# A change to a kernel

A Trainium2 kernel in raw Bass. Each change is traced through the code before it is run; then its result is given, and at the end why.

## The inputs

From the reference program:

~~~python
D_MODEL = 1024
BATCH = 1
SEQ = 256
DEPTH = 2
ROPE_THETA = 10000.0
EPS = 1e-6
LN_EPS = 1e-5
MLA_H = 8
MLA_NOPE = 64
MLA_ROPE = 32
MLA_V = 64
Q_LORA = 256
KV_LORA = 128
ATTN_BLOCK = 128
GDN_H = 4
GDN_DK = 128
GDN_DV = 128
CONV_W = 4
GDN_CHUNK = 64
ML_H = 4
ML_DK = 64
ML_DV = 128
ML_CHUNK = 64
SWA_H = 8
SWA_KV = 2
SWA_D = 64
WINDOW = 128
N_EXPERTS = 64
N_GROUPS = 8
TOPK_GROUPS = 4
TOP_K = 8
D_EXPERT = 256
D_SHARED = 256
ROUTED_SCALE = 2.5
DISPATCH_BLOCK = 128
DN_ALPHA = (2 * DEPTH) ** 0.25
DN_BETA = (8 * DEPTH) ** -0.25
EV_SIZES = (Q_LORA, KV_LORA + MLA_ROPE, GDN_H * GDN_DK, GDN_H * GDN_DK, GDN_H * GDN_DV, GDN_H, GDN_H, GDN_H * GDN_DV)
OD_SIZES = (ML_H * ML_DK, ML_H * ML_DK, ML_H * ML_DV, ML_H, ML_H, ML_H * ML_DV, SWA_H * SWA_D, SWA_KV * SWA_D, SWA_KV * SWA_D)
EV_IN = sum(EV_SIZES)
OD_IN = sum(OD_SIZES)
EV_MIX = MLA_H * MLA_V + GDN_H * GDN_DV
OD_MIX = ML_H * ML_DV + SWA_H * SWA_D
kernel_name = "hybrid_mla_gdn_mlstm_swa_moe_deepnorm"
~~~

The reference program's inputs, by name, type and shape:

~~~text
x: float32 [1, 256, 1024]
positions: int32 [1, 256]
ev_w_in: float32 [1, 1024, 2472]
mla_q_norm: float32 [1, 256]
mla_w_qb: float32 [1, 256, 768]
mla_kv_norm: float32 [1, 128]
mla_w_kvb: float32 [1, 128, 1024]
gdn_conv: float32 [1, 4, 1536]
gdn_a_log: float32 [1, 4]
gdn_dt_bias: float32 [1, 4]
gdn_norm: float32 [1, 128]
ev_w_out: float32 [1, 1024, 1024]
od_w_in: float32 [1, 1024, 2312]
mlstm_b_i: float32 [1, 4]
mlstm_b_f: float32 [1, 4]
mlstm_norm: float32 [1, 512]
swa_sinks: float32 [1, 8]
od_w_out: float32 [1, 1024, 1024]
ln1_g: float32 [2, 1024]
ln1_b: float32 [2, 1024]
router_w: float32 [2, 1024, 64]
router_b: float32 [2, 64]
moe_w_gate: float32 [2, 64, 1024, 256]
moe_w_up: float32 [2, 64, 1024, 256]
moe_w_down: float32 [2, 64, 256, 1024]
shared_w_gate: float32 [2, 1024, 256]
shared_w_up: float32 [2, 1024, 256]
shared_w_down: float32 [2, 256, 1024]
ln2_g: float32 [2, 1024]
ln2_b: float32 [2, 1024]
~~~

## The kernel

This version passes the check below. Parts that the changes do not touch are left out, as marked.

~~~python
from contextlib import ExitStack
import numpy as np
import concourse.bass as bass
from concourse import mybir
F32 = mybir.dt.float32
BF16 = mybir.dt.bfloat16
F32R = mybir.dt.float32r
I32 = mybir.dt.int32
ALU = mybir.AluOpType
ACT = mybir.ActivationFunctionType
AX = mybir.AxisListType
P = 128
D = 1024
S = 256
NT = S // P
KD = D // P
# ... lines 17 to 22 left out
FE = 256
KF = FE // P
# ... lines 25 to 28 left out
RESID_OFFSET = 221120
SHARED_OFFSET = 204736
# ... lines 31 to 49 left out
def named(**parts):
    return type("Parts", (), parts)
# ... lines 52 to 66 left out
def zeroed(nc, made):
    numbers = sorted(sem.num for sem in made.values())
    first = numbers[0]
    for i, n in enumerate(numbers):
        if i + 1 == len(numbers) or numbers[i + 1] != n + 1:
            nc.gpsimd.sem_clear(range(first, n + 1))
            first = numbers[i + 1] if i + 1 < len(numbers) else 0
# ... lines 74 to 80 left out
def over(ap, axis, n):
# ... lines 82 to 84 left out
    return v.to_broadcast(shape)
def persistent(ctx, nc):
# ... lines 87 to 89 left out
    k.x = sb("x_tokens", [P, NT, D])
# ... lines 91 to 93 left out
    k.w_down_both = sb("w_down_ring", [P, 4, KF, D])
    k.w_down = [k.w_down_both[:, i] for i in range(4)]
    k.ln = sb("ln_gain_bias", [P, 2, D])
# ... lines 97 to 119 left out
    k.over_dram = nc.dram_tensor("overflow_table", [MAX_OVER, 4], I32, kind="Internal").ap()
# ... lines 121 to 135 left out
    step = Chain(pool, s.constants)
# ... lines 137 to 141 left out
    step(nc.gpsimd.affine_select(out=k.ident[:], in_=k.ident[:], pattern=[[-1, P]],
                                 compare_op=ALU.not_equal, fill=1.0, base=0, channel_multiplier=1))
    step(nc.gpsimd.tensor_copy(k.ident_bf[:], k.ident[:]))
    step(nc.gpsimd.affine_select(out=k.before_bf[:], in_=k.ones_bf[:], pattern=[[1, P]],
                                 compare_op=ALU.is_gt, fill=0.0, base=0, channel_multiplier=-1))
    step(nc.gpsimd.affine_select(out=k.earlier8[:], in_=k.earlier8[:], pattern=[[1, GROUPS], [-1, GROUPS]],
                                 compare_op=ALU.is_gt, fill=0.0, base=0, channel_multiplier=0))
    step(nc.gpsimd.affine_select(out=k.upto[:], in_=k.ones[:], pattern=[[1, P]],
                                 compare_op=ALU.is_ge, fill=0.0, base=0, channel_multiplier=-1))
    step(nc.gpsimd.affine_select(out=k.no_later[:, P:2 * P], in_=k.no_later[:, P:2 * P], pattern=[[-1, P]],
                                 compare_op=ALU.is_ge, fill=NEG, base=0, channel_multiplier=1))
    step(nc.gpsimd.affine_select(out=k.no_later_T[:], in_=k.no_later_T[:], pattern=[[1, P]],
                                 compare_op=ALU.is_ge, fill=NEG, base=0, channel_multiplier=-1))
    step(nc.gpsimd.affine_select(out=k.off_strict[:], in_=k.off_strict[:], pattern=[[-1, P]],
                                 compare_op=ALU.is_gt, fill=-NEG, base=0, channel_multiplier=1))
    step(nc.gpsimd.affine_select(out=k.block8[:], in_=k.block8[:], pattern=[[-8, P // 8], [0, 8]],
                                 compare_op=ALU.is_ge, fill=0.0, base=0, channel_multiplier=1))
    step(nc.gpsimd.affine_select(out=k.block8[:], in_=k.block8[:], pattern=[[8, P // 8], [0, 8]],
                                 compare_op=ALU.is_ge, fill=0.0, base=7, channel_multiplier=-1))
    step(nc.gpsimd.affine_select(out=k.slot_group[:], in_=k.slot_group[:], pattern=[[-CAPACITY, 2 * NT]],
                                 compare_op=ALU.is_ge, fill=0.0, base=0, channel_multiplier=1))
    step(nc.gpsimd.affine_select(out=k.slot_group[:], in_=k.slot_group[:], pattern=[[CAPACITY, 2 * NT]],
                                 compare_op=ALU.is_ge, fill=0.0, base=CAPACITY - 1, channel_multiplier=-1))
    step(nc.gpsimd.tensor_tensor(k.own_tile[:], k.slot_group[:, 0:NT], k.slot_group[:, NT:], ALU.add))
def residual(nc, k, w, t, half):
    cols = slice(half * BANK, (half + 1) * BANK)
    return nc.vector.scalar_tensor_tensor(w.resid[:, t, cols], k.x[:, t, cols], ALPHA, k.psum[:, 2 * t + half, :],
                                          ALU.mult, ALU.add)
def statistics(nc, dve, step, w, t, half):
    return nc.vector.bn_stats(w.bn[:, t, half, :], w.resid[:, t, half * BANK:(half + 1) * BANK])
def gain_centred(nc, k, w, t, centre, op):
    return nc.vector.scalar_tensor_tensor(w.resid[:, t, :], w.resid[:, t, :], centre, k.ln[:, 0, :], op, ALU.mult)
def scale_shifted(nc, k, w, t):
    return nc.vector.scalar_tensor_tensor(k.x[:, t, :], w.resid[:, t, :], w.rstd[:, t:t + 1], k.ln[:, 1, :], ALU.mult, ALU.add)
def layer_norm_tiles(sb, resid):
    return dict(resid=resid, bn=sb("bn", [P, NT, 2, 6]), meanvar=sb("meanvar", [P, NT, 2]),
# ... lines 178 to 184 stand in the diff
            "match match_bf quad_gates slot_gates gates_read silu h up gather_a gather_b xsel_a xsel_b turned turned_sb "
            "gates matchT match_turned high_a high_b low_a low_b "
            "down_a down_b combined "
            "y_ready variance root resid1 centred1 act_ln normed stored eps")
def load_up(sp, k, d, layer, slot, pair, which, sem):
    sp.dma_start(k.w_up[slot][:].rearrange("p a k f -> p (a k f)").unsqueeze(1).unsqueeze(1),
                 d.moe_up[layer, bass.ds(pair, 1), :, bass.ds(which, 1)].rearrange("i p j n -> p i j n")).then_inc(sem, 16)
def load_down(sp, place, d, layer, pair, which, sem):
    sp.dma_start(place.rearrange("p j n -> p (j n)").unsqueeze(1).unsqueeze(1),
                 d.moe_down[layer, bass.ds(pair, 1), :, bass.ds(which, 1)].rearrange("i p j n -> p i j n")).then_inc(sem, 16)
def load_up_pair(sp, k, d, layer, par, pair, sem):
    sp.dma_start(k.w_up_both[:, 2 * par:2 * par + 2].rearrange("p e a k f -> p (e a k f)").unsqueeze(1),
                 d.moe_up[layer, bass.ds(pair, 1)].rearrange("i p j n -> p i (j n)")).then_inc(sem, 16)
def load_down_pair(sp, places, d, layer, pair, sem):
    sp.dma_start(places.rearrange("p e j n -> p (e j n)").unsqueeze(1),
                 d.moe_down[layer, bass.ds(pair, 1)].rearrange("i p j n -> p i (j n)")).then_inc(sem, 16)
def load_early_experts(sp, k, d, layer, x, places_0_1_free):
    sp.dma_start(k.router_w[:], d.router_w[layer].rearrange("(p k) e -> p k e", k=KD)).then_inc(x.router, 16)
    sp.dma_start(k.router_b[:], d.router_b[layer:layer + 1].to_broadcast([P, N_EXP])).then_inc(x.router, 16)
    for e in range(2):
        places_0_1_free(e)
        load_up(sp, k, d, layer, e, 0, e, x.gu0)
    load_down_pair(sp, k.w_down_both[:, 0:2], d, layer, 0, x.dn0)
def output_and_experts(nc, k, d, layer, x, s, border, chunks, mixer, out=None, fetch_next=None):
    end = STAGE_OFFSET
    def at(name, shape, dt, offset):
        return nc.alloc_sbuf_tensor_at(f"moe{layer}_{name}", shape, dt, offset=offset)
    def sb(name, shape, dt=F32):
# ... lines 213 to 215 left out
        assert end <= SHARED_OFFSET
        return at(name, shape, dt, place)
    w1 = named(**layer_norm_tiles(lambda n, sh: sb(f"mix_{n}", sh), at("mix_resid", [P, NT, D], F32, RESID_OFFSET)))
    w = named(**layer_norm_tiles(sb, at("resid", [P, NT, D], F32, RESID_OFFSET)))
    x_low = at("x_low", [P, NT, KD, P], F32R, RESID_OFFSET)
    x_high = sb("x_high", [P, NT, KD, P], F32R)
# ... lines 222 to 225 left out
    shared_w = at("shared_weights", [P, 2, KD, FE], F32, SHARED_OFFSET)
    high = at("out_high", [P, D], F32R, SHARED_OFFSET)
    low = at("out_low", [P, D], F32R, SHARED_OFFSET + 4 * D)
    matchT = at("matchT", [P, NT, 4, P], F32R, SHARED_OFFSET + 8 * D)
    shared_wd = k.mixT[:].rearrange("p (j c) t -> p j (c t)", j=KF)
# ... lines 231 to 233 left out
    hT = at("hT", [P, KF * P], F32, end)
# ... lines 235 to 244 left out
    sel = sb("sel", [P, NT, N_EXP])
    sel_bf = sb("sel_bf", [P, NT, N_EXP], BF16)
    gsum = sb("gsum", [P, NT])
    ginv = sb("ginv", [P, NT])
    gate = sb("gate", [P, NT, N_EXP])
    gate_parts = sb("gate_parts", [P, NT, N_EXP, 3], BF16)
    place = sb("place", [P, NT, N_EXP])
    sh = sb("shared_h", [P, NT, FE])
    ssilu = sb("shared_silu", [P, NT, FE])
    shT = sb("shared_hT", [P, NT, KF, P])
    count = sb("expert_tokens", [MAX_OVER, NT, N_EXP])
    over1 = sb("over_32", [MAX_OVER, NT, N_EXP])
    over2 = sb("over_64", [MAX_OVER, NT, N_EXP])
    c1 = sb("extra", [MAX_OVER, N_EXP])
    c2 = sb("earlier_expert", [MAX_OVER, N_EXP])
    c3 = sb("extra_before", [MAX_OVER, N_EXP])
    table = sb("table", [MAX_OVER, 4])
    table_i = sb("table_i", [MAX_OVER, 4], I32)
    back_i = at("back_i", [P, MAX_OVER, 4], I32, SHARED_OFFSET + 15 * D)
    back = at("back", [P, MAX_OVER, 4], F32, SHARED_OFFSET + 13 * D)
# ... lines 265 to 270 stand in the diff
        return 7 if early else 6
    def filled(kk):
        return xsel[:, kk, :].rearrange("p (e t s) -> p t e s", e=8, t=NT)
    def gathered(kk):
        return k.psum[:, gather_bank[kk], :].rearrange("p (t e s) -> p t e s", t=NT, e=8)
    def up_view(slot, kk):
        return k.w_up[slot][:, :, kk, :]
    def pe_up(slots, i, taken=None):
        for kk in range(KD):
            if taken is not None and kk == KD - 2:
                nc.tensor.wait_ge(s.xsel_a, taken)
            if taken is not None and kk == KD - 1:
                nc.tensor.wait_ge(s.xsel_b, taken)
            for e in range(2):
                own = (2 * i + e) * SLOTS
                last = nc.tensor.matmul(k.psum[e * SLOTS:(e + 1) * SLOTS, 6, :], xsel[:, kk, own:own + SLOTS],
                                        up_view(slots[e], kk), start=kk == 0, stop=kk == KD - 1)
        return last
    def pe_gather(taken, matched):
        pe_wait = nc.tensor.wait_ge
        pe_wait(s.match, matched)
        for kk in range(KD):
            if kk >= 3:
                pe_wait((s.xsel_a, s.xsel_b)[(kk - 3) % 2], taken + (kk - 3) // 2 + 1)
            for t in range(NT):
                cols = slice(t * 8 * CAPACITY, (t + 1) * 8 * CAPACITY)
                for part in (x_high, x_low):
                    last = nc.tensor.matmul(k.psum[:, gather_bank[kk], cols], part[:, t, kk, :],
                                            match[:, t].rearrange("p e s -> p (e s)"), start=part is x_high, stop=part is x_low)
            last.then_inc((s.gather_a, s.gather_b)[kk % 2], 1)
    def pe_gather_two(bank):
        for c in range(4):
            for t in range(NT):
                cols = slice(c * P + t * 2 * CAPACITY, c * P + (t + 1) * 2 * CAPACITY)
                for part in (x_high, x_low):
                    last = nc.tensor.matmul(k.psum[:, bank, cols], part[:, t, 4 * (bank - 4) + c, :],
                                            match[:, t, 0:2, :].rearrange("p e s -> p (e s)"), start=part is x_high,
                                            stop=part is x_low)
        return last
    def two_filled(first):
        return [xsel[:, first:first + 4, 0:P].rearrange("p c (e t s) -> p c t e s", e=2, t=NT)[:, :, t] for t in range(NT)]
# ... lines 312 to 321 left out
    def pe_turn(early=False):
        for j in range(KF):
# ... lines 324 to 330 left out
    def pe_combine(i, t, halves=(0, 1), begin=False):
        for half in halves:
            for o in (high, low):
                last = nc.tensor.matmul(k.psum[:, 2 * t + half, :], matchT[:, t, i, :],
                                        o[:, half * BANK:(half + 1) * BANK], start=begin and o is high, stop=True,
                                        skip_group_check=True)
        return last
    def pe_down(places, half, bank):
        for j in range(KF):
            for e in range(2):
                last = nc.tensor.matmul(k.psum[e * SLOTS:(e + 1) * SLOTS, bank, :], hT[:, j * P + e * SLOTS:j * P + (e + 1) * SLOTS],
                                        places[e][:, j, half * BANK:(half + 1) * BANK],
                                        start=j == 0, stop=j == KF - 1)
        return last
    def flat(ap):
        return ap.rearrange("p a b -> p (a b)")
    gu, dn = [x.gu0, x.gu1], [x.dn0, x.dn1]
    def sync(sp):
# ... lines 349 to 376 stand in the diff
                refill_down(2 * i + par, i, par, 2 * i + par - 1)
        sp.wait_ge(s.table_back, 16)
        n_over = sp.value_load(k.over_dram[0:1, 2:3], min_val=0, max_val=MAX_OVER)
        with sp.If(n_over > 0):
            sp.wait_ge(s.combined, PAIRS)
            with sp.Fori(0, (n_over + 1) // 2) as i:
                experts = [sp.value_load(k.over_dram[bass.ds(2 * i + j, 1), 0:1], min_val=0,
                                         max_val=N_EXP - 1) for j in range(2)]
                sp.wait_ge(s.combined, i + PAIRS + 2)
                for j, e in enumerate(experts):
                    load_up(sp, k, d, layer, 2 + j, e // 2, e % 2, gu[1])
                    load_down(sp, k.w_down[2 + j], d, layer, e // 2, e % 2, gu[1])
        if fetch_next is not None:
            fetch_next(sp)
        if out is not None:
            sp.wait_ge(s.normed, 1)
            sp.dma_start(out[0:P, :], k.x[:, 0, :]).then_inc(s.stored, 16)
            sp.wait_ge(s.normed, 2)
            sp.dma_start(out[P:, 0:BANK], k.x[:, 1, 0:BANK]).then_inc(s.stored, 16)
            sp.wait_ge(s.stored, 48)
    def tensor(pe):
        mixer.tensor(pe)
        if layer:
            pe.wait_ge(border.cleared, 2)
        for t in range(NT):
            mixer.mixed_tile(pe, t)
            for half in range(2):
                output_product(nc, k, t, half, chunks, begin=False).then_inc(s.mixed, 1)
        def turn_x(t):
            pe.wait_ge(s.normed1, t + 1)
            for b in range(2):
                for c in range(4):
                    last = nc.tensor.transpose(k.psum[:, 4 + b, c * P:(c + 1) * P], k.x[:, t, 4 * b + c:D:KD], k.ident[:])
                last.then_inc(s.xT_psum, 1)
# ... lines 411 to 422 left out
        pe.wait_ge(x.router, 32)
# ... lines 424 to 436 left out
        pe.wait_ge(s.parts, NT)
# ... lines 438 to 442 left out
        def shared_down(t, half):
            for j in range(KF):
                nc.tensor.matmul(k.psum[:, 2 * t + half, :], shT[:, t, j, :], shared_wd[:, j, half * BANK:(half + 1) * BANK],
                                 start=False, stop=True, skip_group_check=True)
        def first_two_pairs():
# ... lines 448 to 453 left out
            pe_turn(early=True).then_inc(s.turned, 1)
# ... lines 455 to 459 left out
            pe.wait_ge(dn[0], 16)
            pe_down(k.w_down[0:2], 0, 4).then_inc(s.down_a, 1)
            pe_down(k.w_down[0:2], 1, 7).then_inc(s.down_b, 1)
            pe.wait_ge(s.shared_h, NT)
            pe.wait_ge(s.h, 2)
            for t in range(NT):
                for j in range(KF):
                    last = nc.tensor.transpose(k.psum[:, 6, (t * KF + j) * P:(t * KF + j + 1) * P],
# ... lines 468 to 473 left out
            pe_turn(early=True).then_inc(s.turned, 1)
            pe_combine(0, 1, begin=True).then_inc(s.combined, 1)
            pe.wait_ge(s.turned_sb, 2)
            pe.wait_ge(dn[1], 16)
            pe_down(k.w_down[2:4], 0, 4).then_inc(s.down_a, 1)
            pe_down(k.w_down[2:4], 1, 7).then_inc(s.down_b, 1)
            pe.wait_ge(s.shared_hT, 1)
        def pair(q, i, first=False, final=False):
            p, par = 4 * q + i, i % 2
            slots, turn = (2 * par, 2 * par + 1), 2 * q + i // 2
# ... lines 484 to 486 left out
            pe.wait_ge(gu[par], 16 * (turn + 1) + 16)
# ... lines 488 to 492 left out
            if i == 3 and not final:
                pe_gather(4 * (q + 1), q + 2)
                pe.wait_ge(s.quad_gates, q + 2)
                pe.wait_ge(s.match_bf, q + 2)
                pe.wait_ge(s.xsel_b, 4 * q + 7)
                pe_slot_gates().then_inc(s.slot_gates, 1)
                pe.wait_ge(s.h, p + 1)
                pe_turn().then_inc(s.turned, 1)
                pe_combine(2, 0)
            else:
                pe_combine((i - 1) % 4, 0)
                pe.wait_ge(s.h, p + 1)
                pe_turn().then_inc(s.turned, 1)
            pe_combine((i - 1) % 4, 1).then_inc(s.combined, 1)
            if i == 0:
                pe_turn_match().then_inc(s.match_turned, 1)
            if first and i == 2:
                pe.wait_ge(s.shared_wd, 16)
                shared_down(0, 0)
                shared_down(0, 1)
            pe.wait_ge(s.turned_sb, p + 1)
# ... lines 514 to 522 stand in the diff
            pe_down(down_places, 0, 4).then_inc(s.down_a, 1)
            pe_down(down_places, 1, 7).then_inc(s.down_b, 1)
        first_two_pairs()
        for i in range(2, 4):
            pair(0, i, first=True)
        with pe.Fori(1, QUADS - 1) as q:
            for i in range(4):
                pair(q, i)
        for i in range(3):
            pair(QUADS - 1, i, final=True)
        pe.wait_ge(s.table_back, 16)
        n_over = pe.value_load(k.over_dram[0:1, 2:3], min_val=0, max_val=MAX_OVER)
        pair(QUADS - 1, 3, final=True)
        shared_down(1, 0)
        pe.wait_ge(s.low_a, PAIRS)
        pe.wait_ge(s.low_b, PAIRS)
        with pe.If(n_over < 1):
            for t in range(NT):
                if t == 1:
# ... lines 542 to 544 left out
        with pe.If(n_over > 0):
# ... lines 546 to 549 left out
            with pe.Fori(0, (n_over + 1) // 2) as i:
# ... lines 551 to 560 left out
                pe_turn_match(1).then_inc(s.turned, 1)
                pe.wait_ge(s.turned_sb, 2 * i + PAIRS + 2)
                pe_down(k.w_down[2:4], 0, 4)
                pe_down(k.w_down[2:4], 1, 7).then_inc(s.down_b, 1)
# ... lines 565 to 568 left out
    def scalar(act):
        mixer.scalar(act)
# ... lines 571 to 576 left out
        def take_xT(t):
            for b in range(2):
                act.wait_ge(s.xT_psum, 2 * t + b + 1)
                nc.scalar.copy(k.xT[:, 4 * b:4 * b + 4, t * P:(t + 1) * P],
                               k.psum[:, 4 + b, :].rearrange("p (c n) -> p c n", c=4)).then_inc(s.xT, 1)
        def high_part(t):
            act.wait_ge(s.normed1, t + 1)
            nc.scalar.copy(x_high[:, t], k.x[:, t, :].rearrange("p (c k) -> p k c", k=KD)).then_inc(s.x_high, 1)
# ... lines 585 to 608 left out
        def take_turned(p, early=False):
            act.wait_ge(s.turned, p + 1)
# ... lines 611 to 617 left out
        def take_high(p):
            act.wait_ge(s.down_a, p + 1)
            nc.scalar.copy(high[:, 0:BANK], k.psum[:, 4, :]).then_inc(s.high_a, 1)
            act.wait_ge(s.down_b, p + 1)
# ... lines 622 to 643 left out
        act.dma_start(back_i[:].rearrange("p b c -> p (b c)"),
                      k.over_dram.rearrange("b c -> (b c)").unsqueeze(0).to_broadcast([P, MAX_OVER * 4])
# ... lines 646 to 655 left out
        with act.If(n_over > 0):
            with act.Fori(0, (n_over + 1) // 2) as i:
# ... lines 658 to 663 left out
                act.wait_ge(s.turned, i + PAIRS + 1)
# ... lines 665 to 668 left out
                act.wait_ge(s.down_b, i + PAIRS + 1)
                nc.scalar.copy(high[:, 0:BANK], k.psum[:, 4, :]).then_inc(s.high_a, 1)
                nc.scalar.copy(high[:, BANK:], last_ps).then_inc(s.high_a, 1)
        if layer == 0:
# ... lines 673 to 675 left out
        if out is not None:
# ... lines 677 to 680 left out
            nc.scalar.activation(w.off_mean[:], w.total[:], ACT.Copy, scale=-1.0 / D).then_inc(s.centred1, 1)
# ... lines 682 to 685 left out
            nc.scalar.activation(w.root[:, 1:2], w.squares[:], ACT.Sqrt, scale=1.0 / D, bias=w.ln_eps[:, 0:1]).then_inc(s.root, 1)
# ... lines 687 to 691 left out
    def gpsimd(pool):
        mixer.gpsimd(pool)
# ... lines 694 to 700 left out
        if layer == 0:
            border.clear_mixer()
            pool.engine_nop().then_inc(border.cleared, 1)
    def vector(dve):
        mixer.vector(dve, Chain(dve, mixer.vec))
        if layer:
            dve.wait_ge(border.cleared, 2)
        step = Chain(dve, s.dve)
# ... lines 709 to 721 left out
        def low_part(t):
            dve.wait_ge(s.x_high, t + 1)
            dve.wait_ge(s.normed1, t + 1)
            nc.vector.tensor_tensor(x_low[:, t], k.x[:, t, :].rearrange("p (c k) -> p k c", k=KD), x_high[:, t],
                                    ALU.subtract).then_inc(s.parts, 1)
# ... lines 727 to 736 left out
        dve.wait_ge(x.router, 32)
# ... lines 738 to 742 left out
        other, own = over(gscore[:], 2, GROUPS), over(gscore[:], 3, GROUPS)
        step(nc.vector.tensor_tensor(cmp_a[:], other, own, ALU.subtract))
        step(nc.vector.scalar_tensor_tensor(cmp_b[:], cmp_a[:], 0.0, over(k.earlier8[:], 1, NT), ALU.is_equal, ALU.mult))
# ... lines 746 to 749 left out
        step(nc.vector.tensor_tensor(grouped, grouped, over(cap[:], 3, GROUP), ALU.min))
# ... lines 751 to 757 left out
        def match_matrix(q):
            slot = over(over(k.slot_no[:], 1, 8), 1, NT)
            places = over(place[:, :, bass.ds(8 * q, 8)], 3, CAPACITY)
# ... lines 761 to 820 left out
                match_matrix(q + 1)
            if i == 3 and not final:
                for c in range(KD // 2):
                    take_selected(4 * (q + 1), c)
                dve.wait_ge(s.slot_gates, q + 2)
                dve.wait_ge(s.h, p + 1)
                read_slot_gates()
            take_low(p)
        gated_h(0, 0)
        shared_h(0)
        gated_h(0, 1)
        shared_h(1)
        take_low(0)
        dve.wait_ge(s.shared_hT_psum, 1)
        nc.vector.tensor_copy(shT[:].rearrange("p t j c -> p (t j c)"), k.psum[:, 6, :]).then_inc(s.shared_hT, 1)
        take_low(1)
        for i in range(2, 4):
            pair(0, i)
# ... lines 839 to 844 stand in the diff
        n_over = dve.value_load(k.over_dram[0:1, 2:3], min_val=0, max_val=MAX_OVER)
        with dve.If(n_over > 0):
            nc.vector.tensor_copy(back[:], back_i[:]).then_inc(s.gates, 1)
            dve.wait_ge(s.gates, 2)
            dve.wait_ge(s.combined, PAIRS + 1)
            slot = over(k.slot_no[:], 1, NT)
            with dve.Fori(0, (n_over + 1) // 2) as i:
                experts = [dve.value_load(k.over_dram[bass.ds(2 * i + j, 1), 0:1], min_val=0,
                                          max_val=N_EXP - 1) for j in range(2)]
                dve.wait_ge(s.combined, i + PAIRS + 2)
                for j, e in enumerate(experts):
                    nc.vector.tensor_scalar(shifted[:, :, j], place[:, :, bass.ds(e, 1)].rearrange("p t o -> p (t o)"),
                                            back[:, bass.ds(2 * i + j, 1), 1], None, ALU.subtract
                                            ).then_inc(s.match, 1)
                    dve.wait_ge(s.match, 4 * i + 2 * j + QUADS + 1)
                    nc.vector.tensor_tensor(match_bf[:, j], slot, over(shifted[:, :, j], 2, CAPACITY), ALU.is_equal)
                    nc.vector.tensor_tensor(match[:, :, j, :], slot, over(shifted[:, :, j], 2, CAPACITY),
                                            ALU.is_equal).then_inc(s.match, 1)
# ... lines 863 to 877 left out
        dve.wait_ge(s.tables, 32)
# ... lines 879 to 909 left out
        else:
            for half in range(2):
                part = slice(half * BANK, (half + 1) * BANK)
                nc.vector.scalar_tensor_tensor(k.x[:, 1, part], w.resid[:, 1, part], w.rstd[:, 1:2], k.ln[:, 1, part], ALU.mult,
# ... lines 914 to 917 left out
EVEN_SEMAPHORES = dict(
    evp="small w1 w2 vec lat_psum lat g_psum tap conv g freq angle sines",
    mla="root normed latT_psum latT q_psum kv_psum q_sb kv_sb q_ready k_ready "
        "qkT_psum qT kT scores masked max probs scaled turned pT mixed done act_ssq",
# ... lines 922 to 954 left out
def even_first_loads(sp, k, d, first):
    xT, w0 = k.xT[:].rearrange("p k t -> p (k t)"), latent_columns(k)
    for quarter, here in enumerate((first.in_0, first.in_1, first.in_2, first.in_3)):
# ... lines 958 to 962 left out
def attention_tensor(nc, pe, s, k, a, meanwhile=None):
    for t in range(NT):
# ... lines 965 to 976 left out
        for half in range(2):
# ... lines 978 to 984 left out
            last.then_inc(s.turned, 1)
# ... lines 986 to 995 left out
def attention_scalar(nc, act, s, k, a, meanwhile=None):
    for t in range(NT):
# ... lines 998 to 1007 left out
        for half in range(2):
            act.wait_ge(s.turned, 2 * t + half + 1)
# ... lines 1010 to 1013 left out
def attention_vector(nc, dve, step, s, k, a, meanwhile=None):
    for t in range(NT):
        keys = (t + 1) * P
        for b in range(4):
            dve.wait_ge(s.scores, 4 * t + b + 1)
            if t:
                dve.wait_ge(s.turned, 2)
            nc.vector.tensor_tensor(a.pr[:, 2 * b:2 * b + 2, 0:keys],
                                    k.psum[:, 4 + b, :].rearrange("p (h c) -> p h c", h=2)[:, :, 0:keys],
                                    over(a.mask[:, 2 * P - keys:], 1, 2), ALU.add).then_inc(s.masked, 1)
# ... lines 1024 to 1047 left out
def rope(nc, step, tmp, first, second, out1, out2, c, sn):
    n = first.shape[1]
    t1, t2, t3, t4 = (x[:, 0:n, :] for x in tmp)
    cc, ss = over(c, 1, n), over(sn, 1, n)
    step(nc.vector.tensor_tensor(t1, first, cc, ALU.mult))
    step(nc.vector.tensor_tensor(t2, second, ss, ALU.mult))
    step(nc.vector.tensor_tensor(t3, second, cc, ALU.mult))
    step(nc.vector.tensor_tensor(t4, first, ss, ALU.mult))
# ... lines 1056 to 1077 left out
def even_mixer(nc, k, d, e, first, x, border, s, m, g):
# ... lines 1079 to 1083 left out
    def again(name, shape, offset):
        return nc.alloc_sbuf_tensor_at(f"even_{name}", shape, F32, offset=offset)
# ... lines 1086 to 1123 left out
    mqT = again("qT", [MLA_QK, MLA_H, S], at_raw)
    wide = again("wide", [P, NT, C], at_pT)
    q, kk_ = again("q", [P, NT, C], at_raw), again("k", [P, NT, C], at_raw + 4 * NT * C)
    v, kb = again("gv", [P, NT, C], at_kT), again("kb", [P, NT, C], at_kT + 4 * NT * C)
    A, B, Z = (again(n, [P, NT, C], at_qk + 4 * NT * C * i) for i, n in enumerate(("ma", "mb", "mz")))
    Cm = again("mc", [P, NT, C], at_v)
    D_tb, Dn_b = again("decay_t_block", [P, NT, C], at_pT), again("decay_n_block", [P, NT, C], at_pT + 4 * NT * C)
    qg1, kg0 = again("qg1", [P, C], at_latT), again("kg0", [P, C], at_acc)
    kbg1, qgT1 = again("kbg1", [P, C], at_v_raw), again("qgT1", [P, H, GD], at_v_raw + 4 * C)
    st = again("state", [P, C], at_tmp)
# ... lines 1134 to 1152 left out
    per_head = lambda ap: over(ap, 2, GD)
    V_STAGES, A_STAGES = (1, 2, 3, 4, 5, 6, 7, 8), (1, 2, 4, 5, 6, 7, 9)
    def reached(stages, n, t):
        return NT * sum(1 for y in stages if y < n) + t + 1
    def sync(sp):
        even_first_loads(sp, k, d, first)
        sp.dma_start(e.cols[:], d.even_cols).then_inc(s.small, 16)
        sp.dma_start(pos_i[:], d.positions_by_tile).then_inc(s.small, 16)
        sp.dma_start(e.a_log[:], d.gdn_a_log.to_broadcast([P, GH])).then_inc(k.s_gdn_w, 16)
        sp.dma_start(e.dt_bias[:], d.gdn_dt_bias.to_broadcast([P, GH])).then_inc(k.s_gdn_w, 16)
        for i, sem in enumerate((s.w1, s.w2, k.s_gv_w)):
            sp.dma_start(slot(1 + i), d.ev_columns[i]).then_inc(sem, 16)
        sp.dma_start(wq, d.mla_w_qb[0].rearrange("(c p) n -> p c n", p=P)).then_inc(k.s_mla_w, 16)
        sp.dma_start(wkv, d.mla_w_kvb[0]).then_inc(k.s_mla_w, 16)
        sp.wait_ge(s.lat_psum, NT)
        sp.dma_start(slot(0), d.ev_columns[3]).then_inc(k.s_z_w, 16)
        sp.dma_start(k.x[:], d.x.rearrange("b (t p) n -> p (b t) n", p=P)).then_inc(first.x, 16)
        sp.dma_start(e.o_gain[:], d.gdn_norm.to_broadcast([P, GD])).then_inc(k.s_gain, 16)
        for i, src in enumerate((d.ln1_g, d.ln1_b)):
            sp.dma_start(k.ln[:, i, :], src[0:1].to_broadcast([P, D])).then_inc(k.s_out_w, 16)
        for half, (used, n) in enumerate(((s.g_psum, QK_CHUNKS), (s.g_psum, G_CHUNKS))):
# ... lines 1174 to 1179 stand in the diff
            for kk in rows:
                last = nc.tensor.matmul(k.psum[:, 5 + t, 0:EV_LAT + 2 * GH], k.xT[:, kk, t * P:(t + 1) * P],
                                        w0[:, kk, :], start=kk == 0, stop=kk == KD - 1)
            return last
        for quarter, here in enumerate((first.in_0, first.in_1, first.in_2)):
            pe.wait_ge(here, 32)
            for t in range(NT):
                latents(t, range(2 * quarter, 2 * quarter + 2))
        pe.wait_ge(first.in_3, 32)
        for t in range(NT):
            latents(t, range(KD - 2, KD)).then_inc(s.lat_psum, 1)
        pe.wait_ge(border.constants, CONSTANT_STEPS)
        def summed_gates():
            pe.wait_ge(g.gates, 1)
            for t in range(NT):
                nc.tensor.matmul(k.psum[:, 7, t * H:(t + 1) * H], k.upto[:], w.g[:, t, :], start=True, stop=True)
                last = nc.tensor.matmul(k.psum[:, 7, (NT + t) * H:(NT + t + 1) * H], k.ones[:], w.g[:, t, :],
                                        start=True, stop=True)
# ... lines 1198 to 1228 left out
        for t in range(NT):
# ... lines 1230 to 1239 left out
            last.then_inc(m.kv_psum, 1)
# ... lines 1241 to 1328 left out
        def turn(t, b, src):
            for h in range(H):
                cols = slice(h * P, (h + 1) * P)
                nc.tensor.transpose(k.psum[:, 4 * t + b, cols], src[:, t, cols], k.ident[:])
        def product(n, t):
# ... lines 1334 to 1341 left out
            if n == 4:
                turn(t, 1, Z)
# ... lines 1344 to 1411 left out
    def scalar(act):
# ... lines 1413 to 1438 left out
        def take_latents(t):
# ... lines 1440 to 1443 left out
            act.wait_ge(m.kv_psum, t + 1)
# ... lines 1445 to 1537 left out
    def gpsimd(pool):
# ... lines 1539 to 1546 left out
        nc.gpsimd.tensor_copy(wide[:].rearrange("p t (h c) -> p (t h) c", h=H),
                              over(w.g.rearrange("p t h -> p (t h)"), 2, GD)).then_inc(g.wide, 1)
        pool.wait_ge(g.decay, 2 + 2 * NT)
        pool.wait_ge(m.done, 4)
        for t in range(NT):
            nc.gpsimd.tensor_tensor(heads(D_tb[:, t, :]), heads(D_t[:, t, :]), over(blk[:], 1, H), ALU.mult).then_inc(g.masks, 1)
            nc.gpsimd.tensor_tensor(heads(Dn_b[:, t, :]), heads(Dn[:, t, :]), over(k.block8[:], 1, H), ALU.mult).then_inc(g.masks, 1)
# ... lines 1554 to 1563 left out
    def vector(dve, step):
# ... lines 1565 to 1585 left out
        step(nc.vector.tensor_tensor(w.x, decay, over(e.dt_bias[:], 1, NT), ALU.add))
# ... lines 1587 to 1629 left out
        for t in range(NT):
            step(nc.vector.tensor_copy(kc[:, t, :, MLA_N:], over(krot[:, t, :], 1, MH)))
# ... lines 1632 to 1668 left out
        one = over(k.ident[:], 1, H)
# ... lines 1670 to 1680 left out
        def evict(n, t):
# ... lines 1682 to 1685 left out
            elif n in (1, 5):
# ... lines 1687 to 1705 left out
        for t in range(NT):
# ... lines 1707 to 1714 left out
            step(nc.vector.tensor_tensor(heads(o[:, t, :]), heads(o[:, t, :]), over(e.o_gain[:], 1, H), ALU.mult))
            step(nc.vector.tensor_tensor(o[:, t, :], o[:, t, :], e.z[:, t, :], ALU.mult))
            nc.vector.engine_nop().then_inc(g.on, 1)
        dve.wait_ge(first.x, 16)
    return named(sync=sync, tensor=tensor, mixed_tile=mixed_tile, scalar=scalar, gpsimd=gpsimd, vector=vector, vec=s.vec,
                 over=lambda sp: sp.wait_ge(g.onT, NT))
# ... lines 1721 to 1747 left out
ODD_SEMAPHORES = dict(
    odp="bias sq_w qk_w kv_w v_w o_w out_w small zeros mask xT_psum xT skv_psum skv sq_psum sq roped mq_psum mk_psum mqT mkT "
        "gates_psum gates_read vec vec_gates act_gates",
    win="v_psum v o_psum o qT_psum kT_psum qT kT scores masked max sunk sink_exp probs scaled turned pT mixed done",
    mem="rows wide_psum cols_psum cols floor qk_psum exps_in exps pairs out_psum num ssq root normed turned mixed")
def odd_mixer(nc, k, d, x, moe, border, p, w, m):
# ... lines 1754 to 1758 left out
    def again(name, shape, offset):
        return nc.alloc_sbuf_tensor_at(f"odd_{name}", shape, F32, offset=offset)
# ... lines 1761 to 1766 left out
    gate_o = take("gate_o", [P, NT, C])
    m_gain = take("m_gain", [P, C])
    rows = {n: take(n, [LH, S]) for n in ("decay", "rest", "stab")}
    sq = take("sq", [P, NT, WH, WD])
    sv = take("sv", [P, NT, WKV, WD])
    sinks = take("sinks", [P, WH])
    nat_gates = take("gates", [P, NT, 2 * LH])
    mx, nb, den, dinv, sunk = (take(n, [P, WH]) for n in ("max", "negmax", "den", "dinv", "sunk"))
    cols = take("cols", [P, 2 * NT, H])
    floor, m_den, m_rden, ssq, root = (take(n, [P, NT, H]) for n in ("floor", "m_den", "m_rden", "ssq", "root"))
    at_gates = end
    raw_i, raw_f, lp, run, off = (take(n, [LH, S]) for n in ("raw_i", "raw_f", "lp", "run", "none"))
    g = named(**{n: take(n, [LH, S])[:] for n in ("mag", "t", "u", "d", "tiny", "log")})
    assert end <= SHARED_OFFSET - 8 * KF * D
    sel = again("head_rows", [H, H, P], at_gates)
    ex = again("exps", [P, H, S + P], at_gates + 4 * C)
    pT = again("pT", [P, 2, 2, WH // 2 * P], SHARED_OFFSET)
    tmp = [again(f"tmp{i}", [P, WH, WD // 2], SHARED_OFFSET + 4 * WH * WD // 2 * i) for i in range(4)]
# ... lines 1785 to 1790 stand in the diff
    group = WH // WKV
    a = named(pr=pr, pT=pT, mx=mx, nb=nb, den=den, dinv=dinv, sunk=sunk, scale=float(WD ** -0.5), mask=window, sinks=sinks, chunk=4,
              qT=lambda h, t: qT[:, h // 2, t * P:(t + 1) * P],
              kT=lambda h, keys: kT[:, h // group, h % 2, 0:keys],
              v=lambda h, kt: sv[:, kt, h // group, :])
    win = d.od_w_in[0].rearrange("(p k) n -> p k n", k=KD)
    kv_w = k.w_down_both[:, 0:2].rearrange("p e j n -> p (e j n)").rearrange("p (k n) -> p k n", k=KD)
    KV, KVG = 2 * WKV * WD, 2 * WKV * WD + 2 * LH
    heads = lambda ap: ap.rearrange("p (h c) -> p h c", h=H)
    bank = lambda b: k.psum[:, b, :]
    wide = lambda h: k.psum[:, 4 + h // 2, (h % 2) * S:(h % 2 + 1) * S]
    pair_bank = (7, 6, 1, 3)
    kv_bank, sq_bank = (6, 0), (7, 1)
    def first_loads(sp):
        sp.wait_ge(border.cleared, 1)
        for i, src in enumerate((d.mlstm_b_i, d.mlstm_b_f)):
            sp.dma_start(k.gate_bias[:, i:i + 1], src.rearrange("o h -> h o")).then_inc(p.bias, 16)
        sp.wait_ge(moe.up, PAIRS - 1)
        sp.dma_start(columns_of(k, 1), win[:, :, OD_SQ:OD_SK]).then_inc(p.sq_w, 16)
        sp.dma_start(columns_of(k, 0), win[:, :, 0:OD_V]).then_inc(p.qk_w, 16)
        sp.wait_ge(moe.down_b, PAIRS - 1)
        sp.dma_start(kv_w[:, :, 0:KV], win[:, :, OD_SK:OD_END]).then_inc(p.kv_w, 16)
        sp.dma_start(kv_w[:, :, KV:KVG], win[:, :, OD_GATES:OD_O]).then_inc(p.kv_w, 16)
    def sync(sp):
        sp.wait_ge(moe.y_ready, 2 * NT)
        sp.dma_start(columns_of(k, 2), win[:, :, OD_V:OD_GATES]).then_inc(p.v_w, 16)
        sp.dma_start(columns_of(k, 3), win[:, :, OD_O:OD_SQ]).then_inc(p.o_w, 16)
        sp.wait_ge(moe.normed, NT)
        sp.dma_start(m_gain[:], d.mlstm_norm.to_broadcast([P, C])).then_inc(p.small, 16)
        sp.dma_start(sinks[:], d.swa_sinks.to_broadcast([P, WH])).then_inc(p.small, 16)
        for i, src in enumerate((d.ln1_g, d.ln1_b)):
            sp.dma_start(k.ln[:, i, :], src[1:2].to_broadcast([P, D])).then_inc(p.out_w, 16)
        sp.wait_ge(border.cleared, 2)
        sp.wait_ge(p.sq_psum, NT)
        load_early_experts(sp, k, d, 1, x, lambda e: sp.wait_ge(p.mk_psum, 1))
        for half, used in enumerate((w.v_psum, w.o_psum)):
# ... lines 1827 to 1832 stand in the diff
            pe.wait_ge(moe.normed, t + 1)
            for b in range(2):
                for c in range(4):
                    last = nc.tensor.transpose(k.psum[:, 4 + b, c * P:(c + 1) * P], k.x[:, t, 4 * b + c:D:KD], k.ident[:])
                last.then_inc(p.xT_psum, 1)
        def tokens(t, weights, place):
            for kk in range(KD):
                last = nc.tensor.matmul(place, k.xT[:, kk, t * P:(t + 1) * P], weights[:, kk, :], start=kk == 0, stop=kk == KD - 1)
            return last
        def channels(i, b):
            for c in range(2):
                for kk in range(KD):
                    last = nc.tensor.matmul(k.psum[:, b, c * S:(c + 1) * S], columns_of(k, 0)[:, kk, i * OD_K + c * P:i * OD_K + (c + 1) * P],
                                            k.xT[:, kk, :], start=kk == 0, stop=kk == KD - 1)
            return last
        turn_x(0)
        pe.wait_ge(p.kv_w, 32)
        for t in range(NT):
# ... lines 1851 to 1878 left out
        def meanwhile(t):
# ... lines 1880 to 1885 left out
            else:
# ... lines 1887 to 1892 left out
                for i, r in enumerate(("rest", "stab")):
# ... lines 1894 to 1911 left out
        for t in range(NT):
            for h in range(H):
                place = k.psum[:, 4 + 2 * t + h // 2, (h % 2) * (LV + 1):(h % 2 + 1) * (LV + 1)]
                for kt in range(t + 1):
                    first = S if kt else t * P
                    last = nc.tensor.matmul(place, weights[:, h, first:first + P], v1[:, kt, h, :], start=kt == 0, stop=kt == t)
# ... lines 1918 to 1920 left out
    def mixed_tile(pe, t):
        def turned(u):
# ... lines 1923 to 1926 left out
            last.then_inc(m.turned, 1)
        if t == 0:
            turned(0)
            output_product(nc, k, 1, 1, WINDOWED, begin=True)
            turned(1)
        pe.wait_ge(m.mixed, t + 1)
    def scalar(act):
        def take_xT(t):
            for b in range(2):
                act.wait_ge(p.xT_psum, 2 * t + b + 1)
# ... lines 1937 to 1989 left out
        for t in range(NT):
            act.wait_ge(m.turned, t + 1)
# ... lines 1992 to 2008 left out
    def vector(dve, step):
# ... lines 2010 to 2033 left out
        def meanwhile(t):
            if t == 0:
# ... lines 2036 to 2040 left out
                step(nc.vector.tensor_copy(sel[:], over(k.ident[0:H, 0:H], 2, P)))
# ... lines 2042 to 2058 left out
            dve.wait_ge(m.exps, 3 * h + 3)
            dve.wait_ge(m.qk_psum, h + 1)
            nc.vector.tensor_tensor(weights[:, h, :], ex[:, h, :], k.psum[:, pair_bank[h], 0:S + P], ALU.mult).then_inc(m.pairs, 1)
        dve.wait_ge(m.floor, 1)
        def sums(t):
            dve.wait_ge(m.num, 2 * t + 2)
            step(nc.vector.scalar_tensor_tensor(m_den[:, t, :], num[:, t, :, LV], -1.0, num[:, t, :, LV], ALU.mult, ALU.max))
            step(nc.vector.tensor_tensor(m_den[:, t, :], m_den[:, t, :], floor[:, t, :], ALU.max))
            step(nc.vector.reciprocal(m_rden[:, t, :], m_den[:, t, :]))
            step(nc.vector.tensor_tensor(heads(o[:, t, :]), num[:, t, :, 0:LV], over(m_rden[:, t, :], 2, LV), ALU.mult))
            step(nc.vector.tensor_tensor(squares[:, t, :], o[:, t, :], o[:, t, :], ALU.mult))
            nc.vector.tensor_reduce(ssq[:, t, :], heads(squares[:, t, :]), AX.X, ALU.add).then_inc(m.ssq, 1)
        def gated(t):
            dve.wait_ge(m.root, t + 1)
            step(nc.vector.reciprocal(root[:, t, :], root[:, t, :]))
            step(nc.vector.tensor_tensor(heads(o[:, t, :]), heads(o[:, t, :]), over(root[:, t, :], 2, LV), ALU.mult))
            nc.vector.tensor_tensor(o[:, t, :], o[:, t, :], gate_o[:, t, :], ALU.mult).then_inc(m.normed, 1)
        sums(0)
        sums(1)
        gated(0)
        gated(1)
    return named(sync=sync, tensor=tensor, mixed_tile=mixed_tile, scalar=scalar, gpsimd=gpsimd, vector=vector, vec=p.vec,
                 first_loads=first_loads, over=lambda sp: sp.wait_ge(m.turned, NT))
def decoder_trunk(nc, d):
    with ExitStack() as ctx:
        k = persistent(ctx, nc)
        border = semaphores(ctx, nc, "border", "cleared zeros constants")
        made_mixer, made_experts = allocated(nc, EVEN_SEMAPHORES), allocated(nc, EXPERT_SEMAPHORES)
        border.clear_mixer, border.clear_experts = (lambda: zeroed(nc, made_mixer)), (lambda: zeroed(nc, made_experts))
        x, moe = semaphore_groups(made_experts, EXPERT_SEMAPHORES)
        *even, first = semaphore_groups(made_mixer, EVEN_SEMAPHORES)
        odd = semaphore_groups(renamed(made_mixer, ODD_SEMAPHORES), ODD_SEMAPHORES)
        e = even_shared(ctx, nc, k, first)
        even_part = even_mixer(nc, k, d, e, first, x, border, *even)
        odd_part = odd_mixer(nc, k, d, x, moe, border, *odd)
        layers = (output_and_experts(nc, k, d, 0, x, moe, border, DELTA, even_part, fetch_next=odd_part.first_loads),
                  output_and_experts(nc, k, d, 1, x, moe, border, MEMORY, odd_part, out=d.out[0]))
        border.last_root = lambda act: layers[0].last_root(act, 1)
        with nc.Block(no_gpsimd_drain=True) as block:
            @block.sync
            def _(sp):
                for layer in layers:
                    layer.sync(sp)
            @block.tensor
            def _(pe):
                for layer in layers:
                    layer.tensor(pe)
            @block.scalar
            def _(act):
                for layer in layers:
                    layer.scalar(act)
            @block.gpsimd
            def _(pool):
                constants_gpsimd(nc, k, border, pool)
                for layer in layers:
                    layer.gpsimd(pool)
            @block.vector
            def _(dve):
                constants_vector(nc, k, border)
                for layer in layers:
                    layer.vector(dve)
# ... lines 2120 to 2122 left out
INPUTS = ("x", "positions", "ev_w_in", "mla_q_norm", "mla_w_qb", "mla_kv_norm", "mla_w_kvb", "gdn_conv", "gdn_a_log",
          "gdn_dt_bias", "gdn_norm", "ev_w_out", "od_w_in", "mlstm_b_i", "mlstm_b_f", "mlstm_norm", "swa_sinks", "od_w_out",
          "ln1_g", "ln1_b", "router_w", "router_b", "moe_w_gate", "moe_w_up", "moe_w_down", "shared_w_gate", "shared_w_up",
          "shared_w_down", "ln2_g", "ln2_b")
# ... lines 2127 to 2129 left out
def laid_out(inputs):
# ... lines 2131 to 2141 left out
    layers, experts = arrays["moe_w_gate"].shape[:2]
    rows = lambda name, *lead: arrays[name].reshape(*lead, P, KD * FE)
    arrays["moe_up"] = np.stack([rows("moe_w_gate", layers, experts), rows("moe_w_up", layers, experts)], axis=3)
    arrays["moe_up"] = arrays["moe_up"].reshape(layers, experts, P, 2 * KD * FE)
    arrays["moe_down"] = arrays["moe_w_down"].reshape(layers, experts, KF, P, D).transpose(0, 1, 3, 2, 4)
    arrays["moe_down"] = arrays["moe_down"].reshape(layers, experts, P, KF * D)
    arrays["shared_up"] = np.stack([rows("shared_w_gate", layers), rows("shared_w_up", layers)], axis=2)
    arrays["shared_up"] = arrays["shared_up"].reshape(layers, P, 2 * KD * FE)
    arrays["shared_down"] = arrays["shared_w_down"].reshape(layers, KF, P, D).transpose(0, 2, 1, 3).reshape(layers, P, KF * D)
    arrays["moe_up"] = arrays["moe_up"].reshape(layers, experts // 2, 2, P, 2 * KD * FE).transpose(0, 1, 3, 2, 4)
    arrays["moe_down"] = arrays["moe_down"].reshape(layers, experts // 2, 2, P, KF * D).transpose(0, 1, 3, 2, 4)
    return {name: np.ascontiguousarray(arrays[name]) for name in LAID_OUT}
def kernel(**inputs):
# ... lines 2155 to 2161 left out
    d.out = nc.dram_tensor("out_x", [1, S, D], F32, kind="ExternalOutput").ap()
# ... lines 2163 to 2165 left out
~~~

## The check

Each version is built for the chip and then run in the instruction-level simulator with its race detector on. The run must end, and the outputs must be finite and agree with the reference within bounds. A version can fail by a data race, a semaphore race, a deadlock, NaN or inf, wrong values, a read of memory that it has not written, or a refusal by the build. The simulator fills memory that was never written with NaN and refuses most reads of bytes that still belong to an earlier tile.

## Change 1, to the kernel above

~~~diff
--- before.py
+++ after.py
@@ -178,7 +178,7 @@
                 root=sb("root", [P, NT]), rstd=sb("rstd", [P, NT]), ln_eps=sb("ln_eps", [P, 1]), early=sb("early", [P, 1]),
                 total=sb("total", [P, 1]), off_mean=sb("off_mean", [P, 1]), squares=sb("squares", [P, 1]))
 EXPERT_SEMAPHORES = dict(
-    experts="router gu0 gu1 dn0 dn1 dn_extra",
+    experts="router gu0 gu1 dn0 dn1 dn_extra dn_gain dn_tokens",
     moe="mixed variance1 root1 normed1 tables shared_w shared_wd xT_psum xT dve x_high parts logits scores selected places "
             "table_sb table_dram "
             "table_back shared_up shared_h shared_silu shared_hT_psum shared_hT "
@@ -265,6 +265,7 @@
     shifted = at("shifted", [P, NT, 2], F32, SHARED_OFFSET + 14 * D)
     extra_down_both = at("w_down_extra", [P, 2, KF, D], F32, SHARED_OFFSET - 2 * 4 * KF * D)
     extra_down = [extra_down_both[:, i] for i in range(2)]
+    third_down = [k.ln[:], k.x[:]]
     up_ps, last_ps = k.psum[:, 6, :], k.psum[:, 7, :]
     gather_bank = (4, 5, 7, 4, 5, 7, 4, 5)
     def turn_bank(early):
@@ -349,28 +350,32 @@
         mixer.sync(sp)
         mixer.over(sp)
         sp.dma_start(shared_w[:].rearrange("p a k f -> p (a k f)"), d.shared_up[layer]).then_inc(s.shared_w, 16)
-        load_down_pair(sp, k.w_down_both[:, 2:4], d, layer, 1, dn[1])
         for e in range(2, 4):
             sp.wait_ge(s.mixed, 1 + e)
             load_up(sp, k, d, layer, e, 1, e - 2, gu[1])
         sp.dma_start(k.mixT[:].rearrange("p k t -> p (k t)"), d.shared_down[layer]).then_inc(s.shared_wd, 16)
+        if layer == 0:
+            load_down_pair(sp, extra_down_both[:], d, layer, 2, x.dn_extra)
         sp.wait_ge(s.normed1, NT)
-        for i, src in enumerate((d.ln2_g, d.ln2_b)):
-            sp.dma_start(k.ln[:, i, :], src[layer:layer + 1].to_broadcast([P, D])).then_inc(s.tables, 16)
+        load_down(sp, third_down[0], d, layer, 3, 0, x.dn_gain)
+        sp.wait_ge(s.xT_psum, 2 * NT)
+        sp.wait_ge(s.parts, NT)
+        load_down(sp, third_down[1], d, layer, 3, 1, x.dn_tokens)
         def refill_up(p, i, par):
             sp.wait_ge(s.up, p - 1)
             load_up_pair(sp, k, d, layer, par, 2 * i + par, gu[par])
-        load_down_pair(sp, extra_down_both[:], d, layer, 2, x.dn_extra)
         def refill_down(p, i, par, freed):
             sp.wait_ge(s.down_b, freed)
             load_down_pair(sp, k.w_down_both[:, 2 * par:2 * par + 2], d, layer, 2 * i + par, dn[par])
         refill_up(2, 1, 0)
         refill_up(3, 1, 1)
-        refill_down(3, 1, 1, 2)
+        refill_down(4, 2, 0, 1)
+        refill_down(5, 2, 1, 2)
         refill_up(4, 2, 0)
-        refill_down(4, 2, 0, 1)
         refill_up(5, 2, 1)
-        refill_down(5, 2, 1, 4)
+        sp.wait_ge(s.down_b, 4)
+        for i, src in enumerate((d.ln2_g, d.ln2_b)):
+            sp.dma_start(k.ln[:, i, :], src[layer:layer + 1].to_broadcast([P, D])).then_inc(s.tables, 16)
         with sp.Fori(3, PAIRS // 2) as i:
             for par in range(2):
                 refill_up(2 * i + par, i, par)
@@ -514,9 +519,13 @@
             if first and i == 2:
                 down_places = extra_down
                 pe.wait_ge(x.dn_extra, 16)
+            elif first:
+                down_places = third_down
+                pe.wait_ge(x.dn_gain, 16)
+                pe.wait_ge(x.dn_tokens, 16)
             else:
                 down_places = [k.w_down[slot] for slot in slots]
-                pe.wait_ge(dn[par], 16 * (turn + 1) if par else 16 * turn)
+                pe.wait_ge(dn[par], 16 * turn)
             if i == 3 and not final:
                 pe.wait_ge(s.xsel_a, 4 * q + 8)
                 pe.wait_ge(s.gates_read, q + 2)
@@ -839,6 +848,9 @@
         with dve.Fori(1, QUADS - 1) as q:
             for i in range(4):
                 pair(q, i)
+        dve.wait_ge(s.down_b, 4)
+        for t in range(NT):
+            step(nc.vector.tensor_tensor(k.x[:, t, :].rearrange("p (c k) -> p k c", k=KD), x_high[:, t], x_low[:, t], ALU.add))
         for i in range(4):
             pair(QUADS - 1, i, final=True)
         dve.wait_ge(s.table_back, 16)
@@ -1174,6 +1186,8 @@
             sp.wait_ge(used, n)
             sp.dma_start(slot(2 + half), d.ev_out[half]).then_inc(k.s_out_w, 16)
         load_early_experts(sp, k, d, 0, x, lambda i: sp.wait_ge(g.z_psum, NT))
+        sp.wait_ge(m.kv_psum, NT)
+        load_down_pair(sp, k.w_down_both[:, 2:4], d, 0, 1, x.dn1)
     def tensor(pe):
         w0 = latent_columns(k).rearrange("p (k n) -> p k n", k=KD)
         def latents(t, rows):
@@ -1785,6 +1799,7 @@
     sk_raw = again("sk_raw", [P, NT, WKV, WD], SHARED_OFFSET + 8 * WH * WD)
     num = again("num", [P, NT, H, LV + 1], SHARED_OFFSET)
     at_qk = SHARED_OFFSET + 16 * C
+    extra_down = again("w_down_extra", [P, 2, KF, D], SHARED_OFFSET - 8 * KF * D)
     qT, kT = again("qT", [P, WH // 2, S], at_qk), again("kT", [P, WKV, 2, S], at_qk + 8 * C)
     o, squares = again("out", [P, NT, C], at_qk), again("squares", [P, NT, C], at_qk + 8 * C)
     pr, weights = again("pr", [P, WH, S], RESID_OFFSET), again("weights", [P, H, S + P], RESID_OFFSET)
@@ -1827,6 +1842,8 @@
             sp.wait_ge(used, NT)
             sp.dma_start(columns_of(k, 2 + half),
                          d.od_w_out[0][:, half * BANK:(half + 1) * BANK].rearrange("(c p) n -> p c n", p=P)).then_inc(p.out_w, 16)
+        load_down_pair(sp, k.w_down_both[:, 2:4], d, 1, 1, x.dn1)
+        load_down_pair(sp, extra_down[:], d, 1, 2, x.dn_extra)
     def tensor(pe):
         pe.wait_ge(border.cleared, 1)
         def turn_x(t):
~~~

### Trace

1. Hunks in order.
   - `EXPERT_SEMAPHORES` gains `dn_gain` and `dn_tokens`.
   - `third_down = [k.ln[:], k.x[:]]` names two persistent tiles as weight places.
   - The expert `sync` loses the pair 1 load. It loads pair 2 earlier and only for layer 0, puts pair 3 into `k.ln` and `k.x`, reorders the refills, and moves the `ln2` loads behind `s.down_b` 4.
   - `pair` in `tensor` reads `third_down` for pair 3, and its odd-parity `dn` wait drops to `16 * turn`.
   - `vector` rebuilds `k.x` from `x_high + x_low` before the last quad.
   - `even_mixer.sync` loads pair 1 into `w_down_both[:, 2:4]` after `m.kv_psum`.
   - `odd_mixer` names `extra_down` at the old address, and its `sync` loads pairs 1 and 2.

2. Shapes. `k.x` is `[P, NT, D]` = [128, 2, 1024], and `k.ln` is `[P, 2, D]`. A down weight is `[P, KF, D]` with KF = 256/128 = 2. So `place.rearrange("p j n -> p (j n)")` gives 2048 columns, and `places[e][:, j, half * BANK:...]` indexes legally. `load_down(..., 3, 0, ...)` and `(3, 1)` fetch the two experts of pair 3, in the order `e` = 0, 1. The SBUF operands and dtypes match the normal places.

3. Is `k.ln` free when `dn_gain` starts? `sp.wait_ge(s.normed1, NT)` precedes it. The gain and shift are read by `gain_centred` and `scale_shifted`, the latter producing the tokens that `normed1` announces. The removed `ln2` load overwrote the same bytes behind the same wait. The new `ln2` load waits `s.down_b` 4, the completion of pair 3's second half on PE. Matmuls complete in program order, so both halves' reads are over. The vector side still has `dve.wait_ge(s.tables, 32)`, reached by two loads of 16.

4. Is `k.x` free when `dn_tokens` starts? Three printed readers follow `normed1`.
   - PE `turn_x` increments `xT_psum` twice per tile, 4 in all, and sync waits `2 * NT` = 4.
   - ACT `high_part` increments `x_high`.
   - DVE `low_part` waits `x_high` t+1 and increments `parts`, and sync waits `NT` = 2.
   
   Thus `parts` 2 follows both ACT reads and both DVE reads. All three are closed by those two waits.

5. Who needs the tokens again? `residual` reads `k.x` near the end. The new code sits after `Fori(1, QUADS - 1)`, waits `s.down_b` 4, and writes each tile through `"p (c k) -> p k c"`, the view that `low_part` read. `x_high` is `[P, NT, KD, P]`, so `x_high[:, t]` is [128, 8, 128] and agrees with k = 8, c = 128. `x_low = x - x_high`, so the sum returns x up to the rounding of the low part, far below a visible error. Two SBUF inputs are legal for a VectorE tensor_tensor.

6. Could the two halves be stale or overwritten at the rebuild? `x_low` shares `RESID_OFFSET` with `w.resid`, which is written by `residual`, later on the same queue. The gathers still read both parts and only read. The Trainium skill says the DRAIN after every VectorE op does not make a same-engine read-after-write safe. Here `down_b` 4 comes from PE, which earlier passed `pe.wait_ge(s.parts, NT)`, so a semaphore path exists from the writes. The rebuilt tile reaches `residual` through `step`, the chain that orders dependent vector instructions. The chain's body and any use of it inside the dynamic loop are left out.

7. The DMA write of `k.x` against the DVE write: PE waits `x.dn_tokens` 16 before reading, and `down_b` 4 follows that read. DMA, PE read and DVE write are ordered in that sequence.

8. The count of `dn1`. The old loads were pairs 1, 3, 5, 7: 16, 32, 48, 64. Now they are 1, 5, 7: 16, 32, 48.
   - Pair 1 waits 16 in `first_two_pairs`.
   - Pair 5 has q = 1, i = 1, `turn` = 2, and waits 32.
   - Pair 7 has `turn` = 3 and waits 48.
   - Middle pair 17: q = 4, `turn` = 8, wait 128. Loads 1, 5, 7, 9, 11, 13, 15, 17 number eight, which is 128.
   - Last pair 31: `turn` 15, 240. The loads are 1 plus 5..31 odd, 1 + 14 = 15.
   
   For parity 0 the loads are 0, 4, 6: pair 4 has `turn` 2, 32, as before. The changed constant agrees at every trip.

9. Can a later DMA fill an earlier wait? The skill's DMA page warns of two transfers in flight sharing a semaphore. Pair 5's load waits `down_b` 2, after PE consumed pair 1. Pair 7's load in the loop waits `down_b` 2*3+1-1 = 6, after pair 5. Only one load is in flight per `dn` semaphore. `dn_gain` and `dn_tokens` are separate and carry one load each per layer.

10. Slots: `refill_down(4, 2, 0, 1)` overwrites places 0, 1 after pair 0, since pair 2 uses `extra_down`. `refill_down(5, 2, 1, 2)` overwrites 2, 3 after pair 1, since pair 3 now uses `third_down`. Pair 6 waits `down_b` 5, after pair 4. No reader is overtaken.

11. Is there a cycle on sync? `refill_up(2)` and `(3)` wait `up` 1 and 2. `down_b` 1 and 2 need `dn0`, `dn1` and the `shared_w` load, all issued earlier. `refill_up(4)` waits `up` 3, and `(5)` waits `up` 4, whose weights are already queued. `down_b` 4 needs `dn_extra`, `dn_gain` and `dn_tokens`, issued before. Pair 4's up and down loads precede the wait on `down_b` 4 too. The queue advances.

12. Early pair 1 load, layer 0: the bytes are places 2, 3, and the guard is `m.kv_psum` NT. The placement of `wq` and `wkv` is left out, as are most of lines 1230 to 1239. The printed `last.then_inc(m.kv_psum, 1)` closes a per-tile PE loop, and earlier matmuls on PE are complete by then. The mixer-semaphore clear must already follow the later sync wait on `g.onT`, so the added wait falls before it.

13. Layer 1 pair 1: sync has passed `moe.normed` NT and `border.cleared` 2, so layer 0's readers of places 2, 3 and the clear of `dn1` are behind. The odd mixer's printed use of the down ring is `[:, 0:2]` only.

14. `dn_extra`, layer 1: the region is the 16384 bytes below `SHARED_OFFSET`. The `take` tiles are held by `assert end <= SHARED_OFFSET - 8 * KF * D`. `ex` spans `at_gates` + 2048 to + 8192, inside the 11264 bytes of eleven 1024-byte tiles taken after `at_gates`. `pT`, `tmp` and `num` start at `SHARED_OFFSET` or above. The odd name's offset equals the expert name's, so pair 2 reads the bytes written.

15. `dn_extra`, layer 0: issued after `mixer.over` and `s.mixed` 4. Even tiles are consumed once `onT` is complete, which also precedes the shared-weight load. The exact placement of small expert tiles is left out. The mixing-norm tiles are the first taken from `STAGE_OFFSET`, and the later expert tiles already coexisted with this region.

16. No fault follows from the printed lines. The riskiest access is pair 3's DMA into `k.x`, closed by `sp.wait_ge(s.parts, NT)` and `sp.wait_ge(s.xT_psum, 2 * NT)`, with the tokens rebuilt before `residual`. The left-out residue is the early load behind `m.kv_psum`. The forecast is a pass.

Verdict before the run: it passes the check (chance of passing: 80 in 100).

### Result

The version read memory that it had not written, or went out of bounds.

~~~text
RuntimeError: Attempt to read data for sbuf tensor moe1_w_down_extra_296 (id: 287) accessed memory that's potentially conflicting with
  - odd_w_down_extra_158 (line 1774, 
~~~

## Trying a fix

The message names the reader, `moe1_w_down_extra`, and a conflicting tensor, `odd_w_down_extra`; it is cut after line 1774, which belongs to the second. Change 1 moved layer 1's pair 2 load into `odd_mixer.sync`, whose destination is the new `again("w_down_extra", ...)`. The expert `tensor` still reads pair 2 through the separate tensor that `at("w_down_extra", ...)` makes. Both start at `SHARED_OFFSET` - 16384, so the bytes agree, but they belong to the odd tensor, and nothing writes the `moe1` one. Layer 0 loads and reads one tensor. A repair has to give load and read one tensor. `odd_mixer` runs first, so handing its tensor out keeps the early load. The other early loads and `third_down` use tensors of `k` on both sides.

~~~diff
--- before.py
+++ after.py
@@ -264,5 +264,5 @@
     back = at("back", [P, MAX_OVER, 4], F32, SHARED_OFFSET + 13 * D)
     shifted = at("shifted", [P, NT, 2], F32, SHARED_OFFSET + 14 * D)
-    extra_down_both = at("w_down_extra", [P, 2, KF, D], F32, SHARED_OFFSET - 2 * 4 * KF * D)
+    extra_down_both = mixer.extra_down if layer else at("w_down_extra", [P, 2, KF, D], F32, SHARED_OFFSET - 2 * 4 * KF * D)
     extra_down = [extra_down_both[:, i] for i in range(2)]
     third_down = [k.ln[:], k.x[:]]
@@ -2096,5 +2096,5 @@
         gated(1)
     return named(sync=sync, tensor=tensor, mixed_tile=mixed_tile, scalar=scalar, gpsimd=gpsimd, vector=vector, vec=p.vec,
-                 first_loads=first_loads, over=lambda sp: sp.wait_ge(m.turned, NT))
+                 first_loads=first_loads, extra_down=extra_down, over=lambda sp: sp.wait_ge(m.turned, NT))
 def decoder_trunk(nc, d):
     with ExitStack() as ctx:
~~~

In layer 1 the DMA and PE now name the same tensor, with the same shape, type and offset, and `x.dn_extra` 16 still orders them. Layer 0 keeps its own tensor. No count or space total changes. The remaining risk is a fault in layer 1 after pair 2, hidden until now: a left-out tile over these bytes, or the rebuilt tokens. Layer 0 uses the same pair 3 and rebuild code, so a pass is likely. Chance of passing: 85 in 100.

The patched version passed the check.

The pass confirms that layer 1's load and its reader have to name one tensor. The patched version was not run on a chip. The patch only quiets the check: it changes the name under which the bytes are tracked, while addresses, waits and the early load stay as change 1 made them. The two hunks depend on each other and were run only together. Making the shared allocation in `persistent`, at the same offset, might also serve; that was not run.

## Why change 1 failed

The rule comes from the message, with the check's limit to most reads: bytes last written under one tensor's name may not, in most reads, be read under another's, even where both names cover the same addresses. In the kernel before the change, one load in the expert `sync` wrote `extra_down_both` in both layers, and PE read that same tensor through `extra_down`.

By the code, PE waits `x.dn_extra` 16 before it reads these bytes, and the Trainium skill's page "DMA: Bandwidth & Descriptors" says the full 16 means the data landed.

On a chip. Only the checker objects to this; by the code and the pages no harm to the result on a chip follows (not run).

The trace in hindsight. Step 14 went wrong. It met the pair and wrote: "The odd name's offset equals the expert name's, so pair 2 reads the bytes written." Equal addresses were assumed to make the read legal. Nobody checked under which name the bytes had been written, although the check refuses "most reads of bytes that still belong to an earlier tile".

The printed code showed it: `at` builds `moe{layer}_{name}` and `again` builds `odd_{name}`, each by its own `nc.alloc_sbuf_tensor_at`. Listing the writers of the expert tensor in layer 1 gives none, because the expert load stands under `if layer == 0:`.

The recount in steps 8 and 14 holds: pair 17 at 128, pair 31 at 240, and `ex` ending at `at_gates` + 8192 inside 11264. Step 16 called the DMA into `k.x` the riskiest access and passed over this one. Its sentence "No fault follows from the printed lines" is false too, and the forecast of a pass falls with step 14.

To carry over. When a load moves into another function that allocates its own tensor at the consumer's address, check that writer and reader use the same tensor, not only the same offset. Do so for each layer in which the old load is now skipped.
